# A change to a kernel

A Trainium2 kernel in raw Bass. Each change is traced through the code before it is run; then its result is given, and at the end why.

## The inputs

From the reference program:

~~~python
D_MODEL = 1024
BATCH = 1
SEQ = 256
DEPTH = 2
GRID_W = 64
CTX_LEN = 256
EPS = 1e-6
ROPE_THETA = 10000.0
Q_BLOCK = 128
N_MOD = 6
CHUNK = 128
A_GROUPS = 4
A_WIDTH = 512
A_HEAD = A_WIDTH // A_GROUPS
B_WIDTH = 512
POOL_WINDOWS = (2, 4, 8, 16)
B_GROUP = B_WIDTH // len(POOL_WINDOWS)
AB_IN = 2 * A_WIDTH + B_WIDTH
AB_OUT = A_WIDTH + B_WIDTH
HEAD_DIM = 64
C_HEADS = 8
C_KV_HEADS = 2
C_Q = C_HEADS * HEAD_DIM
C_KV = C_KV_HEADS * HEAD_DIM
D_HEADS = 8
D_NOPE = 64
D_ROPE = 32
D_V = 64
Q_RANK = 384
KV_RANK = 256
OFF_KC = C_Q
OFF_VC = OFF_KC + C_KV
OFF_CQ = OFF_VC + C_KV
OFF_CKV = OFF_CQ + Q_RANK
OFF_KR = OFF_CKV + KV_RANK
CD_IN = OFF_KR + D_ROPE
CD_OUT = C_HEADS * HEAD_DIM + D_HEADS * D_V
D_FF = 2816
N_EXPERTS = 8
TOP_K = 2
D_FF_EXPERT = 2816
kernel_name = "hybrid_diffusion_prefix_trunk"
_drawn_inputs = setup_inputs
def setup_inputs(seed: int = 0) -> dict:
    key = jax.random.key(seed)
    ks = iter(jax.random.split(key, 32))
    n_even = (DEPTH + 1) // 2
    n_odd = DEPTH // 2
    D = D_MODEL
    def nrm(shape, scale):
        return scale * jax.random.normal(next(ks), shape, jnp.float32)
    def gain(shape):
        return 1.0 + 0.1 * jax.random.normal(next(ks), shape, jnp.float32)
    return {
        "x": nrm((BATCH, SEQ, D), 1.0),
        "c": nrm((BATCH, D), 1.0),
        "ctx": nrm((BATCH, CTX_LEN, D), 1.0),
        "c_ctx": nrm((D,), 1.0),
        "ada_w": nrm((DEPTH, D, N_MOD * D), D ** -0.5),
        "ada_b": nrm((DEPTH, N_MOD * D), 0.02),
        "ab_w_in": nrm((n_even, D, AB_IN), D ** -0.5),
        "a_v_gain": gain((n_even, A_WIDTH)),
        "a_w_s": nrm((n_even, A_GROUPS, CHUNK, CHUNK), CHUNK ** -0.5),
        "a_b_s": gain((n_even, A_GROUPS, CHUNK)),
        "b_w_pool": nrm((n_even, len(POOL_WINDOWS), B_GROUP, B_GROUP), B_GROUP ** -0.5),
        "b_scale": gain((n_even, B_WIDTH)),
        "ab_w_out": nrm((n_even, AB_OUT, D), AB_OUT ** -0.5),
        "ffn_w_gate": nrm((n_even, D, D_FF), D ** -0.5),
        "ffn_w_up": nrm((n_even, D, D_FF), D ** -0.5),
        "ffn_w_down": nrm((n_even, D_FF, D), D_FF ** -0.5),
        "cd_w_in": nrm((n_odd, D, CD_IN), D ** -0.5),
        "c_q_gain": gain((n_odd, HEAD_DIM)),
        "c_k_gain": gain((n_odd, HEAD_DIM)),
        "d_cq_gain": gain((n_odd, Q_RANK)),
        "d_ckv_gain": gain((n_odd, KV_RANK)),
        "d_w_uq": nrm((n_odd, Q_RANK, D_HEADS * (D_NOPE + D_ROPE)), Q_RANK ** -0.5),
        "d_w_ukv": nrm((n_odd, KV_RANK, D_HEADS * (D_NOPE + D_V)), KV_RANK ** -0.5),
        "cd_w_out": nrm((n_odd, CD_OUT, D), CD_OUT ** -0.5),
        "moe_router": nrm((n_odd, D, N_EXPERTS), D ** -0.5),
        "moe_w_gate": nrm((n_odd, N_EXPERTS, D, D_FF_EXPERT), D ** -0.5),
        "moe_w_up": nrm((n_odd, N_EXPERTS, D, D_FF_EXPERT), D ** -0.5),
        "moe_w_down": nrm((n_odd, N_EXPERTS, D_FF_EXPERT, D), D_FF_EXPERT ** -0.5),
        "final_gain": gain((D,)),
    }
def setup_inputs(seed=0):
    import zlib
    import numpy as np
    out = dict(_drawn_inputs(seed))
    spreads = {}
    factors = {'c_q_gain': 8.0, 'c_k_gain': 7.016, 'd_cq_gain': 3.794}
    for name, (base, spread) in spreads.items():
        noise = np.random.default_rng([zlib.crc32(name.encode()), seed]).standard_normal(out[name].shape)
        drawn = base * np.exp(spread * noise) if base else spread * noise
        out[name] = __import__('jax').numpy.asarray(drawn.astype(out[name].dtype))
    for name, factor in factors.items():
        out[name] = (out[name] * factor).astype(out[name].dtype)
    return out
~~~

## The kernel

This version passes the check below. Parts that the changes do not touch are left out, as marked.

~~~python
from contextlib import ExitStack
import numpy as np
import concourse.bass as bass
from concourse import mybir
F32 = mybir.dt.float32
F32R = mybir.dt.float32r
I32 = mybir.dt.int32
U32 = mybir.dt.uint32
ALU = mybir.AluOpType
ACT = mybir.ActivationFunctionType
AX = mybir.AxisListType.X
P = 128
D = 1024
KD = D // P
SEQ = 256
NT = 4
EPS = 1e-6
GRID_W = 64
ROPE_THETA = 10000.0
AW = 512
POOL_WINDOWS = (2, 4, 8, 16)
FF = 2816
NE = 8
SLOTS = 128
FEW = SLOTS // 2
CAPS = (SEQ, SLOTS, SLOTS, SLOTS, FEW, FEW, FEW, FEW)
# ... lines 27 to 33 stand in the diff
ZT0 = {2: 0, 4: 256, 5: 512}
CQ0, CKV0, KR0, CDIN = 768, 1152, 1408, 1440
RAW, SPL = 6, 3
SLAB = 2048
FFI = FF // 256
FIRST_SLABS = [("ada0", (cb, h)) for cb in range(4) for h in range(2)]
MIX_STEPS = [[(4, 0)], [(4, 1), (5, 0)], [(5, 1)], [(6, 0), (6, 1)], [(7, 0)], [(7, 1)]]
MIX_SLABS = []
# ... lines 42 to 50 left out
def ffn_order():
    order = [("ffn0", "g"), ("ffn0", "u"), ("ffn1", "g")]
    for i in range(1, FFI):
        order += [(f"ffn{i}", "u"), (f"down{i - 1}", "d")]
        order += [(f"ada{layer}", (cb, h)) for layer, cb in FFN_BLOCKS[i] for h in range(2)]
        order += [(f"ffn{i + 1}", "g")] if i + 1 < FFI else []
    return order + [(f"down{FFI - 1}", "d")]
def first_slab(kind, c):
    return (4 * c + (2 if kind == "u" else 0)) if c < 5 else (20 if kind == "g" else 21)
# ... lines 60 to 74 stand in the diff
            [("cd_in", 1, list(range(6))), ("uq", 1, [0, 1]), ("ukv", 1, [0]),
             ("cd_out", 1, [(h, q) for h in range(2) for q in range(2)])] +
            [("moe", 1, moe_slabs()), ("over", OVER, [(0, s) for s in range(33)])])
def bank_order():
    out = []
    out.append(("start", 1, [("cT", 0)]))
    for cb in range(4):
        out.append(("ada0", 1, [(("m", cb), 5 + cb % 2, (cb, 1)), (("col", cb), 7)]))
    out.append(("ada0", 1, [(("bc", cb, who), 5 + who) for cb in (4, 5) for who in range(2)] + [(("col", cb), b) for cb, b in ((6, 7), (7, 5), (8, 6), (9, 7))]))
    out.append(("norm0", 1, [(k, k % 5) for k in range(8)]))
    out.append(("wsT", 1, [("wsT", 4)]))
    out.append(("ab_in", 1, [((j, t), (4 * j + t) % 5) + ((j,) if t == 3 else ()) for j in range(6) for t in range(NT)]))
    out.append(("ab_s", 1, [(t, t) for t in range(NT)]))
    for g in (0, 1, 2, 3, 4):
        out.append(("ab_pool", 1, [(g, g)] if g < 4 else []))
        out.append(("ab_yb", 1, [(g - 1, (3 + g) % 5)] if g >= 1 else []))
    out.append(("ab_ya", 1, [(g, (3 + g) % 5) for g in range(4)]))
    out.append(("ab_out", 1, [((h, t), (4 * h + t) % 5) + (((h, 1),) if t == 3 else ()) for h in range(2) for t in range(NT)]))
    out.append(("norm1", 1, [(k, k % 5) for k in range(8)]))
    for i in range(FFI):
        out.append((f"ffn{i}", 1, [(("g", 0), 0), (("g", 1), 1, "g"), (("u", 0), 2), (("u", 1), 3, "u")]))
    for i in range(FFI):
        out.append((f"down{i}", 1, [(o, 4 + o % 4) + (("d",) if o == 7 else ()) for o in range(8)]))
        step = i + 1 if i < FFI - 2 else FFI - 1
        for n, (layer, cb) in enumerate(FFN_BLOCKS[step] if i != FFI - 2 else []):
            if cb in GATE_BLOCKS:
                out.append((f"ada{layer}", 1, [(("bc", cb, who), 4 + n + who) for who in range(2 - layer)]))
            else:
                out.append((f"ada{layer}", 1, [(("col", cb), 4 + n)]))
    out.append(("norm2", 1, [(k, k) for k in range(8)]))
    uses = [(j, t) for j in range(6) for t in range(NT) if t >= 2 or j in (2, 4, 5)]
    out.append(("cd_in", 1, [(u, n % 8) + ((u[0],) if u[1] == 3 else ()) for n, u in enumerate(uses)]))
    out.append(("cq", 1, [(b, b) for b in range(3)]))
    out.append(("ckv", 1, [(b, 4 + b) for b in range(2)]))
    out.append(("uq", 1, [((h, a), 2 * h + a) + ((h,) if a else ()) for h in range(2) for a in range(2)]))
    out.append(("ukv", 1, [((t, h), (4 + 2 * t + h) % 8) + ((0,) if (t, h) == (3, 1) else ()) for t in range(NT) for h in range(2)]))
    out.append(("heads", 1, [("kc", 0), (("qc", 0), 1), (("qc", 1), 2), ("kr", 3)] +
                [(("kd", h), 4 + h % 4) for h in range(8)] + [(("qd", h), h % 4) for h in range(4)]))
    att = []
    for i in range(34):
        if i < 32:
            att.append((("s", i), i % 2))
        if 2 <= i:
            att.append((("o", i - 2), 5 + i % 2))
        if 1 <= i < 33:
            att.append((("t", i - 1), 3 + (i - 1) % 2))
    out.append(("att", 1, att))
    out.append(("oT", 1, [(b, b) for b in range(4)]))
    out.append(("cd_out", 1, [((h, a), 4 + 2 * h + a) + (((h, 1),) if a else ()) for h in range(2) for a in range(2)]))
# ... lines 124 to 157 stand in the diff
    for c in range(6):
        more += [(("g", 0, c), c % 2, (0, last_slab("g", c))), (("u", 0, c), 2 + c % 2, (0, last_slab("u", c)))]
        more += [(("t", 0, c - 1), 4 + (c - 1) % 2)] if c else []
    more += [(("d", 0, 0), 6), (("d", 0, 1), 7, (0, 32)), (("t", 0, 5), 5)]
    out.append(("over", OVER, more + scatter(0)))
    return out
def shape_tables():
    f = np.float32
# ... lines 166 to 173 left out
    t["k_slot"] = np.tile(np.stack([np.arange(SLOTS), np.arange(SLOTS) % FEW]).astype(f) + f(1), (P, 1, 1))
    t["k_expert"] = np.tile(np.stack([np.arange(NE), np.array(CAPS), NE - np.arange(NE)]).astype(f), (P, 1, 1))
# ... lines 176 to 185 left out
    cols = np.tile(np.arange(GRID_W), SEQ // GRID_W).astype(f)
    for name, dim in (("k_ropec", 64), ("k_roped", 32)):
        axis = dim // 2
        inv = (f(ROPE_THETA) ** (-np.arange(0, axis, 2, dtype=f) / f(axis))).astype(f)
        ang = np.concatenate([rows[:, None] * inv, cols[:, None] * inv], -1)
# ... lines 191 to 200 left out
    def wait(self, back=0):
        self.eng.wait_ge(self.sem, self.n - back)
def build(nc, a, out):
    slabs, splits_made, directs_made, landed, held = {}, 0, 0, [0] * RAW, []
    for stage, times, keys in slab_order():
        depth = RAW if times == 1 or len(keys) % RAW == 0 else SPL
        assert times == 1 or len(keys) % depth == 0
        slots = [(len(held) + i) % depth for i in range(len(keys))]
        made = []
        for i, key in enumerate(keys):
# ... lines 211 to 215 left out
            slabs[stage, key] = (number, len(keys), slots[i], landed[slots[i]] + slots[:i].count(slots[i]), slots.count(slots[i]),
                                 freed)
        assert len({kind for kind, _ in made}) == 1
        if made[0][0] == "direct":
            directs_made += len(keys)
        else:
            splits_made += times * len(keys)
        landed = [landed[b] + times * slots.count(b) for b in range(RAW)]
        for turn in range(times):
            held += [(kind, number + turn * len(keys)) for kind, number in made]
    banks, at, signals = {}, [0] * 8, [0] * 8
    for stage, times, uses in bank_order():
        per = [sum(u[1] == b for u in uses) for b in range(8)]
        per_signal = [sum(u[1] == b and len(u) == 2 for u in uses) for b in range(8)]
        use, signal = list(at), list(signals)
        for key, b, *closing in uses:
# ... lines 232 to 235 left out
        at = [at[b] + times * per[b] for b in range(8)]
        signals = [signals[b] + times * per_signal[b] for b in range(8)]
    with ExitStack() as ctx:
# ... lines 239 to 245 left out
        X = sb("X", [P, NT, D])
# ... lines 247 to 250 left out
        C4 = sb("C4", [P, KD, 4], F32R)
        cs = sb("cs", [P, 16])
        mrow = sb("mrow", [P, 2, 512])
        modcol = [sb(f"modcol{i}", [P, 4, KD, 2]) for i in range(2)]
# ... lines 255 to 267 left out
        gateM = sb("gateM", [P, D])
        ps = [ctx.enter_context(nc.psum_tensor(f"bank{i}", [P, 512], F32)) for i in range(8)]
        zone = ExitStack()
        gates = [sb(f"gate_rows{w}", [P, 2, D], into=zone) for w in range(2)]
        Hhi = sb("Hhi", [P, KD, 512], F32R, zone)
        Hlo = sb("Hlo", [P, KD, 512], F32R, zone)
# ... lines 274 to 290 left out
        yacc = sb("yacc", [P, NT, D], into=free1)
# ... lines 292 to 296 left out
        gates1 = sb("gates1", [P, 2, D], into=zone1)
        H1hi = sb("H1hi", [P, KD, 512], F32R, zone1)
        H1lo = sb("H1lo", [P, KD, 512], F32R, zone1)
# ... lines 300 to 302 left out
        kv = sb("kv", [P, NT, D], into=zone1)
# ... lines 304 to 307 left out
        sb("gates1_again", [P, 2, D], into=zone2)
# ... lines 309 to 314 left out
        sb("gates1_third", [P, 2, D], into=zone3)
        oTh = sb("oTh", [P, KD, 256], F32R, zone3)
        oTl = sb("oTl", [P, KD, 256], F32R, zone3)
        zone3.close()
        zone4 = ExitStack()
        h2h = sb("h2h", [P, 2, D], F32R, zone4)
        h2l = sb("h2l", [P, 2, D], F32R, zone4)
        H3h = sb("H3h", [P, KD, 256], F32R, zone4)
        H3l = sb("H3l", [P, KD, 256], F32R, zone4)
        xg = sb("xg", [P, KD, 256], F32R, zone4)
# ... lines 325 to 328 left out
        hah = sb("hah", [P, 2, 256], F32R, zone4)
        hal = sb("hal", [P, 2, 256], F32R, zone4)
# ... lines 331 to 352 left out
        router = sb("router", [P, KD, NE], into=zone4)
        fgain = sb("fgain", [P, D], into=zone4)
        zone5 = ExitStack()
        h2T = sb("h2T", [P, KD, 256], into=zone5)
        xnM = sb("xnM", [P, 2, D], into=zone5)
# ... lines 358 to 369 left out
        hi_ready, slab_used = sem("hi_ready"), sem("slab_used")
# ... lines 371 to 395 left out
        heavy_hi_done, heavy_lo_done, few_silu, zeroed = (sem(n_) for n_ in (
            "heavy_hi_done", "heavy_lo_done", "few_silu", "zeroed"))
# ... lines 398 to 401 left out
        def load(sp, stage, key, src, it=0):
            _, per, slot, _, _, freed = slabs[stage, key]
# ... lines 404 to 409 left out
            _, k, f = src.shape
# ... lines 411 to 418 left out
        def split_hi(act, stage, key, size=SLAB, it=0):
            n0, per, slot, use, uses, _ = slabs[stage, key]
            act.wait_ge(raw_in[slot], 16 * (use + 1) + it * (16 * uses))
# ... lines 422 to 424 left out
        def split_lo(dve, stage, key, size=SLAB, it=0):
            n0, per, slot, _, _, _ = slabs[stage, key]
# ... lines 427 to 429 left out
        def slab(pe, stage, key, shape, it=0):
            n0, per = slabs[stage, key][:2]
            there = n0 // SPL + 1 + it * (per // SPL)
            pe.wait_ge(lo_ready[n0 % SPL], there)
            return view(hi[n0 % SPL], shape), view(lo[n0 % SPL], shape)
        def bank(pe, stage, key, it=0):
            b, r, per = banks[stage, key][:3]
            if r:
                pe.wait_ge(bank_emptied[b], r + it * per)
            return ps[b]
        def filled(ins, stage, key):
            assert banks[stage, key][5] is None
            ins.then_inc(bank_full[banks[stage, key][0]], 1)
        def full(eng, stage, key, it=0, lag=0):
            b, _, _, r, per, closing = banks[stage, key]
            if closing is None:
# ... lines 446 to 452 left out
        def await_emptied(eng, stage, key, it=0, lag=0):
            b, r, per = banks[stage, key][:3]
            eng.wait_ge(bank_emptied[b], r + 1 - lag * per + it * per)
        def product(pe, dst, lh, ll, rh, rl, first, last):
            nc.tensor.matmul(dst, lh, rh, start=first, stop=False, skip_group_check=True)
            nc.tensor.matmul(dst, lh, rl, start=False, stop=False, skip_group_check=True)
            return nc.tensor.matmul(dst, ll, rh, start=False, stop=last, skip_group_check=True)
# ... lines 460 to 473 left out
        def slab_size(stage, key):
            return {"uq": 3 * 384, "cd_in": 8 * min(256, CDIN - 256 * key) if stage == "cd_in" else 0}.get(stage, SLAB)
# ... lines 476 to 489 left out
        def expert_slabs(w):
            s = []
            for c in range(5):
                for kind in "gu":
                    for q in range(2):
                        s.append((kind, c, slice(4 * q, 4 * q + 4), slice(512 * c, 512 * c + 512)))
            s += [(kind, 5, slice(0, 8), slice(2560, 2816)) for kind in "gu"]
            s += [("d", j, slice(2 * j, 2 * j + 2), slice(0, D)) for j in range(11)]
            return s
        ES = expert_slabs(0)
# ... lines 500 to 503 left out
        def turned_by(s):
            return 5 if s == 24 else next((c - 1 for c in range(1, 6) if s == first_slab("u", c)), None)
        def chunk_of(kind, s):
            return next((c for c in range(6) if s == first_slab(kind, c) + (1 if c < 5 else 0)), None)
        block = ctx.enter_context(nc.Block())
        @block.sync
        def _(sp):
            def ada(layer, key):
# ... lines 512 to 521 left out
                load(sp, f"ada{layer}", key, columns(a["ada_w"][layer], slice(4 * h, 4 * h + 4), 512 * cb, 512 * cb + 512))
# ... lines 523 to 531 left out
            for stage, key in FIRST_SLABS + MIX_SLABS:
                if stage == "ab_in":
                    load(sp, stage, key, columns(a["ab_w_in"][0], slice(0, 8), 256 * key, 256 * key + 256))
                elif stage == "ab_out":
                    h, q = key
                    load(sp, stage, key, columns(a["ab_w_out"][0], slice(4 * q, 4 * q + 4), 512 * h, 512 * h + 512))
# ... lines 538 to 549 left out
            for j in range(6):
                load(sp, "cd_in", j, columns(a["cd_w_in"][0], slice(0, 8), 256 * j, min(256 * j + 256, CDIN)))
            for h in range(2):
                load(sp, "uq", h, columns(a["d_w_uq"][0], slice(0, 3), 384 * h, 384 * h + 384))
            load(sp, "ukv", 0, columns(a["d_w_ukv"][0], slice(0, 2), 0, D))
            for h in range(2):
                for q in range(2):
                    load(sp, "cd_out", (h, q), columns(a["cd_w_out"][0], slice(4 * q, 4 * q + 4), 512 * h, 512 * h + 512))
            mw = {k: a[n][0].rearrange("e (k p) f -> e p k f", p=P)
                  for k, n in (("g", "moe_w_gate"), ("u", "moe_w_up"), ("d", "moe_w_down"))}
            def light(stage, w, s, e, it):
                kind, _, ks, fs = ES[s]
# ... lines 562 to 565 left out
            for kind, n in MOE:
                if kind == "hg":
                    load(sp, "moe", (kind, n), mw["g"][bass.ds(heaviest, 1), :, :, 256 * n:256 * n + 256].rearrange("e p k f -> p (e k) f"))
                elif kind == "hu":
                    load(sp, "moe", (kind, n), mw["u"][bass.ds(heaviest, 1), :, :, 256 * n:256 * n + 256].rearrange("e p k f -> p (e k) f"))
                elif kind == "hd":
# ... lines 572 to 588 left out
        def _(act):
# ... lines 590 to 594 left out
            def splits(stage, *keys, it=0, size=SLAB):
                for key in keys:
# ... lines 597 to 614 left out
            def norm(i, layer, kinds):
# ... lines 616 to 618 left out
                for k in range(8):
# ... lines 620 to 622 left out
                    for who in ((1, 0) if i < 3 else (0,)):
                        cols = slice(256 * (1 - who), 256 * (2 - who)) if i < 3 else slice(0, 256)
                        ins = nc.scalar.activation(ht[:, k % 2, cols] if i < 3 else h2T[:, k, :], b[:, cols], ACT.Identity,
# ... lines 626 to 811 left out
            def heavy_silu(n):
                b = full(act, "moe", ("hg", n))
                if n:
                    await_emptied(act, "moe", ("hu", n - 1))
                emptied(nc.scalar.activation(hsg, b[:], ACT.Silu), "moe", ("hg", n))
            def heavy_hi(n):
                await_emptied(act, "moe", ("hu", n))
                if n:
                    full(act, "moe", ("hd", n - 1, 3))
                nc.scalar.activation(hah[:], ham.rearrange("p (k s) -> p k s", k=2), ACT.Copy).then_inc(heavy_hi_done, 1)
            for p in range(len(MOE) + SPL):
# ... lines 823 to 825 left out
                if w == "hg":
                    heavy_silu(s)
                if w == "hu":
                    heavy_hi(s)
                if (w, s) == ("hu", 0):
# ... lines 831 to 835 left out
                if w in LIGHT:
                    few = CAPS[w] == FEW
                    if chunk_of("g", s) is not None:
                        (few_copy if few else silu_e)(*(("g",) if few else ("moe",)), w, chunk_of("g", s))
                    if chunk_of("u", s) is not None and few:
# ... lines 841 to 845 left out
                    if w + 1 < NE and CAPS[w + 1] == SLOTS:
# ... lines 847 to 850 left out
                    elif w + 1 < NE and s in (23, 26):
                        gathered_few(w + 1, "xh" if s == 23 else "xl")
# ... lines 853 to 856 left out
                if w in LIGHT and CAPS[w] == FEW and turned_by(s) is not None:
                    few_gate(w, turned_by(s))
                w, s = back(p, 1)
                if w in LIGHT and CAPS[w] == FEW and turned_by(s) is not None:
# ... lines 861 to 889 left out
        def _(dve):
            chain = Count(dve, dve_chain)
            V = nc.vector
            def splits(stage, *keys, it=0, size=SLAB):
                for key in keys:
# ... lines 895 to 899 left out
            def inverse_root(i, parts):
                for p_, (dst, src, n_) in enumerate(parts):
                    ins = V.tensor_scalar(dst, src, 1.0 / n_, EPS, ALU.mult, ALU.add)
                    if p_ < len(parts) - 1:
# ... lines 904 to 906 left out
            def normalise(i):
                tiles = NORM_TILES[i]
                dve.wait_ge(sumsq[i], len(tiles))
                cols = (slice(None), slice(tiles[0], 4), slice(0, 1))
                inverse_root(i, [(rstd[cols], ssq[cols], D)])
                chain.mark(V.reciprocal(rstd[cols], root[cols]))
# ... lines 913 to 919 left out
            def residual(stage, key, n_, t, gate, tmp, ready):
                h = key[0]
                cols = slice(512 * h, 512 * h + 512)
# ... lines 923 to 925 left out
                emptied(V.tensor_tensor(tmp, b[:], gate[:, cols], ALU.mult), stage, key)
                await_emptied(dve, stage, key)
                V.tensor_tensor(X[:, t, cols], X[:, t, cols], tmp, ALU.add).then_inc(ready, 1)
# ... lines 929 to 942 left out
            def direct(layer, cb, h):
                number, _, slot, use, _, _ = slabs[f"ada{layer}", (cb, h)]
# ... lines 945 to 1015 left out
            for t in range(NT):
                b = full(dve, "ab_s", t)
                for g in range(4):
                    cols = slice(g * P, (g + 1) * P)
                    ins = V.scalar_tensor_tensor(out=u[:, t, cols], in0=b[:, cols], scalar=bs_col[:, g:g + 1], in1=u[:, t, cols],
# ... lines 1021 to 1100 left out
            for o in range(8):
                t, cols = o % 4, slice(512 * (o // 4), 512 * (o // 4) + 512)
                add_down(10, [o])
                await_emptied(dve, "down10", o)
                chain.mark(V.tensor_tensor(yacc[:, t, cols], yacc[:, t, cols], gates[int(t < 2)][:, 1, cols], ALU.mult))
                chain.wait()
                V.tensor_tensor(X[:, t, cols], X[:, t, cols], yacc[:, t, cols], ALU.add).then_inc(x_ready[1], 1)
# ... lines 1108 to 1140 left out
            for n_, (stage, b_, cols, col) in enumerate(COMPRESSED):
                await_emptied(dve, stage, b_)
                hi_lo(H1hi[:, col, 0:cols], H1lo[:, col, 0:cols], X[:, 0, (n_ % 2) * 512:(n_ % 2) * 512 + cols], cqn_ready)
# ... lines 1144 to 1233 left out
            for h in range(2):
                for k in range(4 * h, 4 * h + 4):
                    await_emptied(dve, "norm3", k)
                hi_lo(H3h[:, 4 * h:4 * h + 4, :], H3l[:, 4 * h:4 * h + 4, :], h2T[:, 4 * h:4 * h + 4, :], h3_ready)
# ... lines 1238 to 1277 left out
            def place(w):
                rows = slot_rows if CAPS[w] == SLOTS else few_rows
# ... lines 1280 to 1282 left out
            for b_ in range(4):
                b = full(dve, "route", ("back", b_))
                dve.wait_ge(h2_hi, b_ + 1)
                cols = slice((b_ % 2) * 512, (b_ % 2 + 1) * 512)
                emptied(V.tensor_tensor(h2l[:, b_ // 2, cols], b[:], h2h[:, b_ // 2, cols].bitcast(F32), ALU.subtract),
# ... lines 1288 to 1360 left out
                emptied(V.tensor_tensor(amt[:, c % 2, 0:n_], b[:, n_:2 * n_], sgt[:, c % 2, 0:n_], ALU.mult), "moe", ("t", w, c))
# ... lines 1362 to 1365 left out
                                aT[:, 4 * c:4 * c + n_, FEW:P].bitcast(F32), ALU.subtract).then_inc(turned_lo, 1)
            def heavy_product(n):
                await_emptied(dve, "moe", ("hg", n))
                b = full(dve, "moe", ("hu", n))
                if n:
                    dve.wait_ge(heavy_lo_done, n)
                emptied(V.tensor_tensor(ham, b[:], hsg, ALU.mult), "moe", ("hu", n))
# ... lines 1373 to 1382 stand in the diff
            def gate_of(w):
                return lambda t: gate_r[:, t, w:w + 1]
            for p in range(len(MOE) + SPL):
                w, s = back(p)
                if w == "hu":
                    heavy_product(s)
                if p < len(MOE):
                    split_lo(dve, "moe", MOE[p])
                if w == "hu":
                    heavy_lo(s)
                if w == "hd":
                    heavy_add(s, range(2))
                if back(p, 1)[0] == "hd":
                    heavy_add(back(p, 1)[1], range(2, 4))
                if w in LIGHT:
                    few = CAPS[w] == FEW
                    if not few and chunk_of("u", s) is not None:
# ... lines 1400 to 1412 left out
                    if (w, s) == (3, 22):
                        V.tensor_copy(xg[:, :, P:P + FEW], zeros[:].unsqueeze(1).to_broadcast([P, KD, FEW])).then_inc(zeroed, 1)
                    if (w, s) == (3, 32):
                        V.tensor_copy(aT[:, :, P:P + FEW], zeros[:].unsqueeze(1).to_broadcast([P, 22, FEW])).then_inc(zeroed, 1)
                if w in LIGHT and CAPS[w] == FEW and turned_by(s) is not None:
                    few_product(w, turned_by(s))
                w, s = back(p, 1)
                if w in LIGHT and CAPS[w] == FEW and turned_by(s) is not None:
# ... lines 1421 to 1456 left out
            inverse_root(6, [(rstd[:, 0:2, 0:1], ssq[:, 0:2, 0:1], D)])
# ... lines 1458 to 1463 left out
        def _(pe):
            T = nc.tensor
            def used(ins):
                ins.then_inc(slab_used, 1)
            def columns_of(cb):
# ... lines 1469 to 1473 left out
                filled(ins, "ada0", ("col", cb))
            def rows_of(cb, h):
                b = bank(pe, "ada0", ("m", cb)) if h == 0 else ps[banks["ada0", ("m", cb)][0]]
                wh, wl = slab(pe, "ada0", (cb, h), (4, 512))
                for k in range(4):
                    T.matmul(b[0:4, :], C4[:, 4 * h + k, :], wh[:, k, :], start=(h == 0 and k == 0), stop=False)
                    ins = T.matmul(b[0:4, :], C4[:, 4 * h + k, :], wl[:, k, :], start=False, stop=(h == 1 and k == 3))
                used(ins)
            def spread(layer, cb):
                st, sums = f"ada{layer}", acc[:, DIRECT.index((layer, cb)) % 2, :, :]
                rows_done(pe, layer, cb)
                if cb in GATE_BLOCKS:
                    for who in range(2 - layer):
                        filled(T.matmul(bank(pe, st, ("bc", cb, who))[:], ones[:], sums[:, who, :], start=True, stop=True),
# ... lines 1488 to 1494 left out
                filled(ins, st, ("col", cb))
            def norm(i):
                tiles = NORM_TILES[i]
                pe.wait_ge(xn_ready[i], len(tiles))
                for k in range(8):
# ... lines 1500 to 1502 left out
                    filled(ins, f"norm{i}", k)
            def project(stage, keys, blocks, tiles, left, bank_of, ready=None):
                k0 = 0
                for s_, (key, width) in enumerate(keys):
                    wh, wl = slab(pe, stage, key, (blocks, width))
                    for t in tiles:
                        b = bank(pe, stage, bank_of(t)) if s_ == 0 else ps[banks[stage, bank_of(t)][0]]
                        for k in range(blocks):
# ... lines 1511 to 1513 left out
                            ins = product(pe, b[:, 0:width], lh, ll, wh[:, k, :], wl[:, k, :], s_ == 0 and k == 0,
                                          s_ == len(keys) - 1 and k == blocks - 1)
                        if s_ == len(keys) - 1 and t != tiles[-1]:
                            filled(ins, stage, bank_of(t))
                    used(ins)
# ... lines 1519 to 1523 left out
            filled(T.transpose(bank(pe, "start", "cT")[:, 0:29], crows[:], ident[0:29, 0:29]), "start", "cT")
# ... lines 1525 to 1538 left out
            filled(ins, "wsT", "wsT")
# ... lines 1540 to 1543 left out
            for t in range(NT):
# ... lines 1545 to 1548 left out
                filled(ins, "ab_s", t)
            def pool(g):
# ... lines 1551 to 1557 left out
                filled(ins, "ab_pool", g)
            def yb(g):
                await_emptied(pe, "ab_pool", g)
                filled(T.matmul(bank(pe, "ab_yb", g)[:], wpool[:, g, :], pooledT[:, g % 2, :], start=True, stop=True), "ab_yb", g)
# ... lines 1562 to 1566 left out
            for g in range(4):
# ... lines 1568 to 1571 left out
                filled(ins, "ab_ya", g)
# ... lines 1573 to 1581 left out
            def hidden(kind, i):
                wh, wl = slab(pe, f"ffn{i}", kind, (8, 256))
                for b_ in range(2):
                    b = bank(pe, f"ffn{i}", (kind, b_))
                    for k in range(KD):
                        if kind == "g" and i == 0 and b_ == 0:
                            pe.wait_ge(h_ready[1], k + 1)
                        cols = slice(b_ * P, (b_ + 1) * P)
                        ins = product(pe, b[:], wh[:, k, cols], wl[:, k, cols], Hhi[:, k, :], Hlo[:, k, :], k == 0, k == KD - 1)
                    if b_ == 0:
                        filled(ins, f"ffn{i}", (kind, b_))
# ... lines 1593 to 1595 left out
                used(ins)
            def down(i):
                pe.wait_ge(ff_ready, i * 2 + 2)
                wh, wl = slab(pe, f"down{i}", "d", (2, D))
                for o in range(8):
                    t, h = o % 4, o // 4
                    b = bank(pe, f"down{i}", o)
                    for k in range(2):
                        cols, toks = slice(512 * h, 512 * h + 512), slice(t * P, (t + 1) * P)
                        ins = product(pe, b[:], acth[:, i % 2, k, toks], actl[:, i % 2, k, toks], wh[:, k, cols],
                                      wl[:, k, cols], k == 0, k == 1)
                    if o < 7:
                        filled(ins, f"down{i}", o)
                used(ins)
# ... lines 1610 to 1625 left out
            for b_ in range(3):
# ... lines 1627 to 1629 left out
                filled(ins, "cq", b_)
            for b_ in range(2):
# ... lines 1632 to 1635 left out
                filled(ins, "ckv", b_)
# ... lines 1637 to 1639 left out
            wh, wl = slab(pe, "ukv", 0, (2, D))
            for t in range(NT):
                for h in range(2):
                    b = bank(pe, "ukv", (t, h))
                    for k in range(2):
                        toks, cols = slice(t * P, (t + 1) * P), slice(512 * h, 512 * h + 512)
                        ins = product(pe, b[:], H1hi[:, 4 + k, toks], H1lo[:, 4 + k, toks], wh[:, k, cols], wl[:, k, cols],
                                      k == 0, k == 1)
                    if (t, h) != (3, 1):
                        filled(ins, "ukv", (t, h))
            used(ins)
# ... lines 1651 to 1654 left out
            filled(ins, "heads", "kc")
            for i in range(2):
# ... lines 1657 to 1661 left out
                filled(ins, "heads", ("qc", i))
# ... lines 1663 to 1666 left out
            filled(ins, "heads", "kr")
            for h in range(8):
# ... lines 1669 to 1672 left out
                filled(ins, "heads", ("kd", h))
            pe.wait_ge(rope_ready, 2)
            for i in range(4):
# ... lines 1676 to 1680 left out
                filled(ins, "heads", ("qd", i))
            for key in ["kc", "kr"] + [("qc", i) for i in range(2)] + [("kd", h) for h in range(8)] + [("qd", i) for i in range(4)]:
                await_emptied(pe, "heads", key)
            for i in range(34):
                if i < 32:
                    br, h, a_ = unit(i)
                    toks = slice(a_ * P, (a_ + 1) * P)
                    rows = slice(64 * (h // 4), 64 * (h // 4) + 64)
                    q_, k_ = (qdT[0:96, h, toks], kdT[0:96, h, :]) if br else (qcT[rows, h % 4, toks], kcT[rows, :])
                    filled(T.matmul(bank(pe, "att", ("s", i))[:], q_, k_, start=True, stop=True), "att", ("s", i))
                if 2 <= i:
# ... lines 1692 to 1701 left out
                    filled(ins, "att", ("o", i - 2))
                if 1 <= i < 33:
# ... lines 1704 to 1707 left out
                    filled(ins, "att", ("t", i - 1))
            for i in (30, 31):
                await_emptied(pe, "att", ("o", i))
            for b_ in range(4):
# ... lines 1712 to 1716 left out
                filled(ins, "oT", b_)
# ... lines 1718 to 1726 left out
            for t in range(2):
                for k in range(KD):
                    ins = T.matmul(b[:, t * NE:(t + 1) * NE], h2T[:, k, t * P:(t + 1) * P], router[:, k, :],
                                   start=(k == 0), stop=(k == KD - 1))
            filled(ins, "route", "logits")
            for b_ in range(4):
# ... lines 1733 to 1736 left out
                filled(ins, "route", ("back", b_))
# ... lines 1738 to 1743 left out
            filled(T.matmul(b[:, 8:16], tri, chosen[:, 1, :], start=False, stop=True), "route", "cum")
            def gather_rows(stage, part, w, h, par, it=0):
                src = h2h if part == "xh" else h2l
# ... lines 1747 to 1752 left out
                filled(ins, stage, (part, w, h))
            def gather_few(part, w):
                src = h2h if part == "xh" else h2l
                b = bank(pe, "moe", (part, w))
                for k in range(KD):
                    for t in range(2):
                        ins = T.matmul(b[:, k * FEW:(k + 1) * FEW], src[:, t, k * P:(k + 1) * P], Pm[:, w % 2, t, 0:FEW],
                                       start=(t == 0), stop=(t == 1))
                filled(ins, "moe", (part, w))
            def gather_places(stage, w, par, it=0):
                b = bank(pe, stage, ("pt", w), it)
# ... lines 1764 to 1774 stand in the diff
                        kk = q * blocks + k
                        ins = product(pe, b[:, 0:n_], xg[:, kk, 0:P], xg[:, kk, P:2 * P], wh[:, k, :], wl[:, k, :],
                                      kk == 0, kk == KD - 1)
                    used(ins)
            def few_features(kind, w, c, only):
                n_ = 512 if c < 5 else 256
# ... lines 1781 to 1786 stand in the diff
                        kk = q * blocks + k
                        T.matmul(b[:, 0:n_], xg[:, kk, 0:P], wh[:, k, :], start=(kk == 0), stop=False, skip_group_check=True)
                        ins = T.matmul(b[:, 0:n_], xg[:, kk, FEW:FEW + P], wl[:, k, :], start=False, stop=(kk == KD - 1),
                                       skip_group_check=True)
                    used(ins)
            def turn(st, w, c, it=0):
                await_emptied(pe, st, ("u", w, c), it)
                b = bank(pe, st, ("t", w, c), it)
                for j in range(4 if c < 5 else 2):
                    ins = T.transpose(b[:, j * P:(j + 1) * P], ame[:, c % 2, j * P:(j + 1) * P], ident[:])
                filled(ins, st, ("t", w, c))
            def few_turn(w, c):
# ... lines 1799 to 1801 left out
                b = bank(pe, "moe", ("t", w, c))
                for i, src in enumerate((sge, ame)):
                    for j in range(n_):
                        c0 = (i * n_ + j) * FEW
                        ins = T.matmul(b[:, c0:c0 + FEW], src[:, c % 2, j * P:(j + 1) * P], pair[:], start=True, stop=True)
                filled(ins, "moe", ("t", w, c))
            def down_e(st, w, it=0):
# ... lines 1809 to 1814 stand in the diff
                        await_emptied(pe, st, ("t", w, (2 * j + 1) // 4), it)
                    wh, wl = slab(pe, st, (w, 22 + j), (2, D), it)
                    for h in range(2):
                        for k in range(2):
                            kk, cols = 2 * j + k, slice(512 * h, 512 * h + 512)
                            if few:
                                T.matmul(out_banks[h][:], aT[:, kk, 0:P], wh[:, k, cols], start=(kk == 0), stop=False, skip_group_check=True)
                                ins = T.matmul(out_banks[h][:], aT[:, kk, FEW:FEW + P], wl[:, k, cols], start=False, stop=(kk == 21),
                                               skip_group_check=True)
                            else:
                                ins = product(pe, out_banks[h][:], aT[:, kk, 0:P], aT[:, kk, P:2 * P], wh[:, k, cols], wl[:, k, cols],
                                              kk == 0, kk == 21)
                        if j == 10 and h == 0:
                            filled(ins, st, ("d", w, 0))
                    used(ins)
# ... lines 1830 to 1838 left out
                    if CAPS[w + 1] == SLOTS:
                        if j in (0, 1):
                            gather_rows("moe", "xh", w + 1, j, (w + 1) % 2)
                        if j in (3, 4):
                            gather_rows("moe", "xl", w + 1, j - 3, (w + 1) % 2)
                    elif j in (1, 4):
                        gather_few("xh" if j == 1 else "xl", w + 1)
                    if j == 5:
                        gather_places("moe", w + 1, (w + 1) % 2)
            def scatter(st, w, par, it=0):
                for o in range(4):
                    t, h = o // 2, o % 2
# ... lines 1851 to 1877 stand in the diff
                else:
                    keys = ("xl", w), ("pt", w)
                for key in keys:
                    await_emptied(pe, st, key, it)
            pe.wait_ge(h3_ready, 2)
# ... lines 1883 to 1893 stand in the diff
                        for part in ("xh", "xl"):
                            for h in range(2):
                                gather_rows("moe", part, 1, h, 1)
                        gather_places("moe", 1, 1)
                    if c == 0:
                        arrived("moe", w)
                        if w == 4:
                            pe.wait_ge(zeroed, 1)
                    parts = 2 if c < 5 else 1
                    for kind, only in (("g", range(parts)), ("u", range(1)), ("u", range(1, parts))):
                        if few and only:
                            few_features(kind, w, c, only)
                        elif only:
                            features("moe", kind, w, c, only=only)
                        if (kind, only) != ("u", range(1)):
                            continue
                        if c and few:
# ... lines 1911 to 1918 stand in the diff
                        scatter("moe", w - 1, (w - 1) % 2)
                if w == 4:
                    pe.wait_ge(zeroed, 2)
                down_e("moe", w)
            for h in range(2):
                await_emptied(pe, "moe", ("d", NE - 1, h))
            scatter("tail", NE - 1, (NE - 1) % 2)
            pe.wait_ge(routed, 1)
            with pe.Fori(0, OVER) as j:
                more = pe.value_load(over_i[0:1, 0, bass.ds(j, 1)], min_val=0, max_val=NE)
                with pe.If(more > 0):
                    pe.wait_ge(over_p_ready, j * 2 + 2)
                    for part in ("xh", "xl"):
# ... lines 1932 to 1943 left out
                    scatter("over", 0, 0, j)
# ... lines 1945 to 1947 left out
def kernel(**inputs):
# ... lines 1949 to 1953 left out
    given.update(shape_tables())
    for name, value in given.items():
        arrays[f"in_{name}_dram"] = value
        args[name] = nc.dram_tensor(f"in_{name}_dram", value.shape, mybir.dt.from_np(value.dtype), kind="ExternalInput").ap()
    out = nc.dram_tensor("out_0_dram", (1, SEQ, D), F32, kind="ExternalOutput").ap()
# ... lines 1959 to 1961 left out
~~~

## The check

Each version is built for the chip and then run in the instruction-level simulator with its race detector on. The run must end, and the outputs must be finite and agree with the reference within bounds. A version can fail by a data race, a semaphore race, a deadlock, NaN or inf, wrong values, a read of memory that it has not written, or a refusal by the build. The simulator fills memory that was never written with NaN and refuses most reads of bytes that still belong to an earlier tile. The race detector takes semaphore waits and drains, with what follows from them, as order. Queue order serves between TensorE's matmuls and transposes, except in the row-tile case below; on another engine it does not order a compute instruction's write after an earlier compute instruction's read, whatever the distance. It also counts as data races, when nothing orders them, two engines on one PSUM bank and 32-partition quadrant, reads included; two matmuls from different row tiles of one tiling mode into one bank and quadrant; and two Pool instructions in which different Q7 cores both read or both write the same 16 partitions, the cores being counted from each operand's start partition. A wait on an engine's compute instruction covers its earlier compute instructions. Most reads of SBUF or PSUM bytes last written under another tensor's name are refused, padding included.

## Change 1, to the kernel above

~~~diff
--- before.py
+++ after.py
@@ -27,7 +27,9 @@
 LIGHT = range(1, NE)
 OVER = 3
 CHUNKS = FF // 256
-HEAVY_AT = {(1, 0): 0, (4, 1): 1, (4, 3): 2, (4, 4): 3, (5, 1): 4, (5, 3): 5, (5, 4): 6, (6, 1): 7, (6, 3): 8, (7, 1): 9, (7, 3): 10}
+HEAVY_POINTS = [(w, s) for w in range(4, NE) for s in (5, 9, 13, 17, 20, 23, 27, 31)]
+HEAVY_BEFORE = {(1, 0): [("hg", 0), ("hu", 0)], (1, 3): [("hd", 0)]}
+HEAVY_BEFORE.update({at: [(kind, n)] for at, (n, kind) in zip(HEAVY_POINTS, [(n, k) for n in range(1, CHUNKS) for k in ("hg", "hu", "hd")])})
 GATE_BLOCKS = (4, 5, 10, 11)
 KIND = {0: 0, 1: 1, 3: 2, 4: 3}
 CD_TILES = [range(4) if j in (2, 4, 5) else range(2, 4) for j in range(6)]
@@ -60,15 +62,8 @@
 def moe_slabs():
     order = []
     for w in LIGHT:
-        for c in range(6):
-            n = HEAVY_AT.get((w, c))
-            parts = 2 if c < 5 else 1
-            order += [("hg", n), ("hu", n)] if n is not None else []
-            order += [(w, first_slab("g", c) + q) for q in range(parts)]
-            order += [(w, first_slab("u", c))]
-            order += [("hd", n)] if n is not None else []
-            order += [(w, first_slab("u", c) + q) for q in range(1, parts)]
-        order += [(w, 22 + j) for j in range(11)]
+        for s in range(33):
+            order += HEAVY_BEFORE.get((w, s), []) + [(w, s)]
     return order
 def slab_order():
     return ([(stage, 1, [key]) for stage, key in FIRST_SLABS + MIX_SLABS + ffn_order()] +
@@ -124,34 +119,49 @@
     out.append(("norm3", 1, [(k, k) for k in range(8)]))
     out.append(("route", 1, [("logits", 0), ("cum", 1), (("back", 0), 2), (("back", 1), 3), (("back", 2), 4),
                              (("back", 3), 5)]))
-    def gather(w, banks_):
+    def gather(w):
         if CAPS[w] == SLOTS:
-            keys = [("xh", w, 0), ("xh", w, 1), ("xl", w, 0), ("xl", w, 1), ("pt", w)]
-        else:
-            keys = [("xh", w), ("xl", w), ("pt", w)]
-            banks_ = banks_[0], banks_[2], banks_[4]
-        return list(zip(keys, banks_))
+            return dict(zip([("xh", w, 0), ("xh", w, 1), ("xl", w, 0), ("xl", w, 1), ("pt", w)], (4, 5, 6, 7, 1) if w == 1 else (0, 2, 1, 3, 4)))
+        return {("xh", w): 0, ("xl", w): 2, ("pt", w): 4}
     def scatter(w):
         return [(("y", w, o), 4 + o) for o in range(4)]
     def last_slab(kind, c):
         return first_slab(kind, c) + (1 if c < 5 else 0)
-    def heavy_in(n, c):
-        return [(("hg", n), c % 2, ("hg", n)), (("hu", n), 2 + c % 2, ("hu", n))]
-    def heavy_out(n, c):
-        return [(("hd", n, o), (6, 7, 4 + c % 2, 5 - c % 2)[o]) + ((("hd", n),) if o == 3 else ()) for o in range(4)]
+    def heavy(w, s):
+        uses = []
+        for kind, n in HEAVY_BEFORE.get((w, s), []):
+            if kind == "hd":
+                fourth = {23: 2, 27: 0, 31: 2}.get(s, 6)
+                uses += [(("hd", n, o), (1, 3, 5, fourth)[o]) + ((("hd", n),) if o == 3 else ()) for o in range(4)]
+            else:
+                uses.append(((kind, n), 1 if kind == "hg" else 3, (kind, n)))
+        return uses
     moe = []
     for w in LIGHT:
-        for c in range(6):
-            n = HEAVY_AT.get((w, c))
-            moe += heavy_in(n, c) if n is not None else []
-            moe += gather(1, (4, 5, 6, 7, 1)) if (w, c) == (1, 0) else []
-            moe.append((("g", w, c), c % 2, (w, last_slab("g", c))))
-            moe.append((("u", w, c), 2 + c % 2, (w, last_slab("u", c))))
-            moe += [(("t", w, c - 1), 4 + (c - 1) % 2)] if c else []
-            moe += heavy_out(n, c) if n is not None else []
-            moe += scatter(w - 1) if c == 0 and w > 1 else []
-        moe += [(("d", w, 0), 6), (("d", w, 1), 7, (w, 32)), (("t", w, 5), 5)]
-        moe += gather(w + 1, (0, 2, 1, 3, 4)) if w + 1 < NE else []
+        two = CAPS[w] == SLOTS
+        coming = gather(w + 1) if w + 1 < NE else {}
+        arrives = {22: ("xh", 0), 23: ("xh", 1), 25: ("xl", 0), 26: ("xl", 1)} if w + 1 < NE and CAPS[w + 1] == SLOTS else {23: ("xh",), 26: ("xl",)}
+        for s in range(33):
+            moe += heavy(w, s)
+            if (w, s) == (1, 0):
+                moe += list(gather(1).items())
+            for c in range(6):
+                if s == first_slab("g", c):
+                    moe.append((("g", w, c), c % 2 if two else 0, (w, last_slab("g", c))))
+                if s == first_slab("u", c):
+                    moe.append((("u", w, c), 2 + (c % 2 if two else 0), (w, last_slab("u", c))))
+                    moe += [(("t", w, c - 1), 4 + ((c - 1) % 2 if two else 0))] if c else []
+            if s == 3 and w > 1:
+                moe += scatter(w - 1)
+            if s == 22:
+                moe += [(("d", w, 0), 6), (("d", w, 1), 7, (w, 32))]
+            if s == 24:
+                moe.append((("t", w, 5), 5 if two else 4))
+            if coming and s in arrives:
+                key = (arrives[s][0], w + 1) + arrives[s][1:]
+                moe.append((key, coming[key]))
+            if coming and s == 27:
+                moe.append((("pt", w + 1), coming["pt", w + 1]))
     out.append(("moe", 1, moe))
     out.append(("tail", 1, scatter(NE - 1)))
     more = [(("xh", 0, 0), 0), (("xh", 0, 1), 2), (("xl", 0, 0), 1), (("xl", 0, 1), 3), (("pt", 0), 4)]
@@ -1373,10 +1383,13 @@
             def heavy_lo(n):
                 dve.wait_ge(heavy_hi_done, n + 1)
                 V.tensor_tensor(hal[:], ham.rearrange("p (k s) -> p k s", k=2), hah[:].bitcast(F32), ALU.subtract).then_inc(heavy_lo_done, 1)
+            heavy_down_in = {n: w for (w, _), parts in HEAVY_BEFORE.items() for kind, n in parts if kind == "hd"}
             def heavy_add(n, outs):
                 for o in outs:
                     t, h = o // 2, o % 2
                     b = full(dve, "moe", ("hd", n, o))
+                    if n:
+                        await_emptied(dve, "moe", ("y", heavy_down_in[n] - 1, o))
                     y = yM[:, t, 512 * h:512 * h + 512]
                     emptied(V.scalar_tensor_tensor(out=y, in0=b[:], scalar=gate_r[:, t, 0:1], in1=y, op0=ALU.mult, op1=ALU.add),
                             "moe", ("hd", n, o))
@@ -1764,11 +1777,40 @@
                 for t in range(2):
                     ins = T.transpose(b[:, t * P:(t + 1) * P], Pm[:, par, t, :].bitcast(F32), ident[:])
                 filled(ins, stage, ("pt", w))
+            def heavy_features(kind, n):
+                b = bank(pe, "moe", (kind, n))
+                wh, wl = slab(pe, "moe", (kind, n), (KD, 256))
+                for b_ in range(2):
+                    for k in range(KD):
+                        cols = slice(b_ * P, (b_ + 1) * P)
+                        ins = product(pe, b[:, 256 * b_:256 * b_ + 256], wh[:, k, cols], wl[:, k, cols], H3h[:, k, :], H3l[:, k, :],
+                                      k == 0, k == KD - 1)
+                used(ins)
+            def heavy_down(n):
+                pe.wait_ge(heavy_lo_done, n + 1)
+                wh, wl = slab(pe, "moe", ("hd", n), (2, D))
+                for o in range(4):
+                    t, h = o // 2, o % 2
+                    b = bank(pe, "moe", ("hd", n, o))
+                    for k in range(2):
+                        toks, cols = slice(t * P, (t + 1) * P), slice(512 * h, 512 * h + 512)
+                        ins = product(pe, b[:], hah[:, k, toks], hal[:, k, toks], wh[:, k, cols], wl[:, k, cols], k == 0, k == 1)
+                    if o < 3:
+                        filled(ins, "moe", ("hd", n, o))
+                used(ins)
+            def heavy_before(w, s):
+                for kind, n in HEAVY_BEFORE.get((w, s), []):
+                    if kind == "hd":
+                        heavy_down(n)
+                    else:
+                        heavy_features(kind, n)
             def features(st, kind, w, c, it=0, only=None):
                 n_ = 512 if c < 5 else 256
                 b = bank(pe, st, (kind, w, c), it)
                 parts = 2 if c < 5 else 1
                 for q in range(parts) if only is None else only:
+                    if st == "moe" and first_slab(kind, c) + q:
+                        heavy_before(w, first_slab(kind, c) + q)
                     blocks = KD // parts
                     wh, wl = slab(pe, st, (w, first_slab(kind, c) + q), (blocks, n_), it)
                     for k in range(blocks):
@@ -1781,6 +1823,7 @@
                 b = bank(pe, "moe", (kind, w, c))
                 parts = 2 if c < 5 else 1
                 for q in only:
+                    heavy_before(w, first_slab(kind, c) + q)
                     blocks = KD // parts
                     wh, wl = slab(pe, "moe", (w, first_slab(kind, c) + q), (blocks, n_))
                     for k in range(blocks):
@@ -1809,6 +1852,8 @@
                 out_banks = [bank(pe, st, ("d", w, h), it) for h in range(2)]
                 few = st == "moe" and CAPS[w] == FEW
                 for j in range(11):
+                    if st == "moe":
+                        heavy_before(w, 22 + j)
                     if few:
                         pe.wait_ge(turned_lo, 6 * (w - 4) + (2 * j + 1) // 4 + 1)
                     else:
@@ -1851,27 +1896,6 @@
                     b = bank(pe, st, ("y", w, o), it)
                     T.matmul(b[:], PT[:, par, t, :], yeh[:, h, :], start=True, stop=False)
                     filled(T.matmul(b[:], PT[:, par, t, :], yel[:, h, :], start=False, stop=True), st, ("y", w, o))
-            def heavy_features(kind, n):
-                b = bank(pe, "moe", (kind, n))
-                wh, wl = slab(pe, "moe", (kind, n), (KD, 256))
-                for b_ in range(2):
-                    for k in range(KD):
-                        cols = slice(b_ * P, (b_ + 1) * P)
-                        ins = product(pe, b[:, 256 * b_:256 * b_ + 256], wh[:, k, cols], wl[:, k, cols], H3h[:, k, :], H3l[:, k, :],
-                                      k == 0, k == KD - 1)
-                used(ins)
-            def heavy_down(n):
-                pe.wait_ge(heavy_lo_done, n + 1)
-                wh, wl = slab(pe, "moe", ("hd", n), (2, D))
-                for o in range(4):
-                    t, h = o // 2, o % 2
-                    b = bank(pe, "moe", ("hd", n, o))
-                    for k in range(2):
-                        toks, cols = slice(t * P, (t + 1) * P), slice(512 * h, 512 * h + 512)
-                        ins = product(pe, b[:], hah[:, k, toks], hal[:, k, toks], wh[:, k, cols], wl[:, k, cols], k == 0, k == 1)
-                    if o < 3:
-                        filled(ins, "moe", ("hd", n, o))
-                used(ins)
             def arrived(st, w, it=0):
                 if st == "over" or CAPS[w] == SLOTS:
                     keys = ("xl", w, 1), ("pt", w)
@@ -1883,11 +1907,8 @@
             for w in LIGHT:
                 few = CAPS[w] == FEW
                 for c in range(6):
-                    n = HEAVY_AT.get((w, c))
-                    if n is not None:
-                        heavy_features("hg", n)
-                        heavy_features("hu", n)
                     if (w, c) == (1, 0):
+                        heavy_before(1, 0)
                         for b_ in range(4):
                             await_emptied(pe, "route", ("back", b_))
                         pe.wait_ge(p_ready, 2)
@@ -1911,8 +1932,6 @@
                             few_turn(w, c - 1)
                         elif c:
                             turn("moe", w, c - 1)
-                        if n is not None:
-                            heavy_down(n)
                     if c == 0 and w > 1:
                         for h in range(2):
                             await_emptied(pe, "moe", ("d", w - 1, h))
~~~

### Trace

**Step 1, the hunks.**
1. Tables: `HEAVY_AT` is replaced by `HEAVY_POINTS` and `HEAVY_BEFORE`.
2. `moe_slabs`: the heavy slabs go before named (w, s).
3. `bank_order`: experts with 64 slots use bank 0 for g, 2 for u, 4 for t. Heavy takes 1, 3, 5 and a fourth bank.
4. `heavy_add` gains a DVE wait on y of the previous expert.
5. `heavy_features` and `heavy_down` move up, and `heavy_before` is new.
6. `features`, `few_features` and `down_e` call `heavy_before`.
7. The main PE loop loses its heavy calls, except `heavy_before(1, 0)`.

**Step 2, the table.** `CHUNKS` is 2816//256 = 11, so chunks 1..10 by three kinds give 30 entries against 32 points. By hand: hg1 (4,5), hu1 (4,9), hd1 (4,13), hg2 (4,17), hu2 (4,20), hd2 (4,23), hg3 (4,27), hu3 (4,31), hd3 (5,5), hd4 (5,17), hd5 (5,27), hd6 (6,9), hd7 (6,20), hd8 (6,31), hd9 (7,13), hg10 (7,17), hu10 (7,20), hd10 (7,23). Chunk 0 sits at (1,0) and (1,3). All 33 heavy slabs appear once, and the slab total is 33 + 231 = 264, as before.

**Step 3, does PE use slabs in `moe_slabs` order?** `slab_used` is a count, so any swap breaks `full` on closing keys. At (1,0), PE runs `heavy_before(1, 0)` and then `features` skips s = 0 through `and first_slab(kind, c) + q`. For u, c = 0, q = 1 the slab is 3, so hd0 comes before it, which is the list's order. In `few_features` each q calls first, and s = 0 has no entry for w ≥ 4. `down_e` calls with 22 + j. For c = 5 the slabs are 20 and 21, one call each. `only=range(1,1)` is empty and skipped. The orders agree for the first, middle and last items. The "over" stage is excluded by `st == "moe"`; `few_features` serves only "moe".

**Step 4, per-bank order, w = 1.** PE: hg0 bank 1, hu0 bank 3, gather(1) 4, 5, 6, 7, 1, g bank 0, u bank 2, then hd0 in 1, 3, 5, 6, then g(1,1) bank 1. `bank_order` emits `heavy(w, s)` before the others at each s, and gives the same sequence in each bank. From s = 22 the gathers after slabs 22, 23, 25, 26 and pt after 27 match `j in (0, 1)`, `(3, 4)` and `j == 5`.

**Step 5, per-bank order, w ≥ 4.** PE's scatter stands after the kind loop of c = 0, thus after slab 3. The table puts it at s == 3, and slab 4 opens nothing in banks 4 to 7. Bank 4: y0 at 3, t0..t4 after 6, 10, 14, 18, 21, t5 at 24, pt at 27. The call of `few_turn` for c = 5 is left out; `turned_by(24)` being 5 agrees with the table. Bank 5: y1, then hd. Bank 6: y2, hd at 5..20, d0 at 22. After 22 the fourth bank is 2 at s = 23 (u5 before, xl after 26), 0 at s = 27 (xh after 23) and 2 at s = 31 (xl after 26). In `few_features`, `bank` for g5 is awaited before `heavy_before(w, 20)`, but bank 0 is not one of heavy's there. No bank sees a swapped use.

**Step 6, an accumulation group interrupted.** hg1 at (4,5) falls between q = 0 and q = 1 of g(4,1), whose bank is 0. The Trainium skill's PSUM page says a first matmul clears the bits of its own bank only. Heavy goes to bank 1. hd2 at 23 interrupts d in 6 and 7, and uses 1, 3, 5, 2. The partial sums are kept. In a heavy bank the second half's start clears bits while the first half is finished, so nothing is lost.

**Step 7, does single buffering of g and u lock up?** g(w,c) ends at slab 4c+1 and ACT empties it at the step whose `back(p)` is that slab, three entries later. PE waits before 4c+4, with 4c+3 used. ACT at that step needs only the slab three back. The tight case is u4 (ends at 19) against u5 (slab 21): ACT's step carries slab 21's split, which needs slab 19 used. That is satisfied before PE stops. t in bank 4: t4 after 21, t5 after 24; DVE reaches `few_product(w, 4)` once 21 is used. No cycle.

**Step 8, heavy's handshake.** hd waits `heavy_lo_done, n + 1`, given by DVE at the step hu + 3. The shortest distances are hu0, 0, 1, 2, hd0 and hu2, 20, 21, 22, hd2: DVE needs only hu used. hah is rewritten after `full(act, "moe", ("hd", n - 1, 3))`, and hal after `heavy_hi_done`. ham follows `heavy_lo_done, n`. These are the same guards, and still closed.

**Step 9, yM.** Two DVE instructions on the same bytes of one tile, one of them a write, need a wait or an explicit drain between them; the Trainium skill's Vector page says the DRAIN does not make a same-engine read after a write safe. heavy_add(n) after heavy_add(n-1): DVE's `full` follows PE's wait on `heavy_lo_done` n+1, which covers DVE's earlier adds. heavy_add after y: o = 0 is in bank 1 while y0 to y3 are in banks 4 to 7, so the wait for its own bank no longer orders them. The new `await_emptied(dve, "moe", ("y", heavy_down_in[n] - 1, o))` does. Every hd with n ≥ 1 lies at s ≥ 5, after scatter(w-1), so the named y is the latest. y after heavy_add: hd8 at (6,31) is added by the steps carrying (7,0) and (7,1). PE's wait on `lo_ready` for slab (7,2) covers them before the scatter after 3. Ordered.

**Step 10, can that wait hang DVE on itself?** hd3 stands between (5,4) and (5,5). If the y(4) additions were issued at `back(p)` of (5,5) or later, heavy_add(3) would wait for instructions behind it, and PE would also stand at bank 5. The old layout put hd no earlier than after slab 6, so it does not prove the point. The y addition lines are left out. The scatter comes right after slab 3, so an addition at 3 or 4 is natural and enough. This remains open.

**Step 11, the rest.** Names: `HEAVY_BEFORE` is defined after `NE` and `CHUNKS`, and the comprehension for `heavy_down_in` binds w and n rightly, n = 0 being skipped by `if n`. No new tile or space arises. The moved functions have unchanged bodies. ACT's `(w, s) == ("hu", 0)` branch still meets hg0, hu0, (1,0) in a row.

**Step 12, weighing.** Slab order, bank order, handshakes and yM ordering close. The riskiest new access is heavy_add's read of yM after the y additions, closed by the new `await_emptied`. What could fail is a hang if unseen y additions come later than slab (5,4). The forecast is a pass, with deadlock as the main alternative.

Verdict before the run: it passes the check (chance of passing: 76 in 100).

### Result

The version passed the check. It also gave the right result on a Trainium2 chip.

## Why change 1 passed

A near version failed with a data race:

~~~text
RaceCondition: Single-core race (core 0)
READ(X) without proper synchronization with prior op WRITE(X) which is DVE instruction #1219, but this READ is only synchronized with DVE instructions through #1218.
Prior Instruction I-6759 : DVE TensorScalarPtr wait:S[bank_full7]>=28 out=[dt.float32@X_set+1536:[[4096, 128], [1, 512]]] in=[dt.float32@bank7_set:[[512, 128], [1, 512]], dt.float32@gate_r_set+12:[[16, 128], [1, 1]], dt.float32@X_set+1536:[[4096, 128], [1, 512]]] op0=AluOpType.mult reverse0=False op1=AluOpType.add reverse1=False apply_transpose=False is_tensor_scalar_addr=False is_scalar_tensor_tensor=True is_tensor_tensor_scan=False negate_second_output=False  update:S[bank_emptied7]++1
[cut]
~~~

From that version to this one:

~~~diff
--- before.py
+++ after.py
@@ -1384,8 +1384,11 @@
                 dve.wait_ge(heavy_hi_done, n + 1)
                 V.tensor_tensor(hal[:], ham.rearrange("p (k s) -> p k s", k=2), hah[:].bitcast(F32), ALU.subtract).then_inc(heavy_lo_done, 1)
+            heavy_down_in = {n: w for (w, _), parts in HEAVY_BEFORE.items() for kind, n in parts if kind == "hd"}
             def heavy_add(n, outs):
                 for o in outs:
                     t, h = o // 2, o % 2
                     b = full(dve, "moe", ("hd", n, o))
+                    if n:
+                        await_emptied(dve, "moe", ("y", heavy_down_in[n] - 1, o))
                     y = yM[:, t, 512 * h:512 * h + 512]
                     emptied(V.scalar_tensor_tensor(out=y, in0=b[:], scalar=gate_r[:, t, 0:1], in1=y, op0=ALU.mult, op1=ALU.add),
~~~

In `heavy_add(n, outs)` DVE reads and rewrites `y = yM[...]`, which the additions of the scattered rows `("y", w - 1, o)` also wrote. The rule is the check's: the race detector takes semaphore waits and drains, with what follows from them, as order, and DVE's queue order is none; the Trainium skill's Vector page says of the chip that the DRAIN does not make a same-engine read after a write safe.

In the starting kernel `heavy_out` gave o = 0 and o = 1 banks 6 and 7. PE's wait for bank 7 to be emptied therefore covered y3 before o = 1, 2 and 3 were filled, and bank 6 (y2) covered y0 for o = 0. The new banks `(1, 3, 5, fourth)` never include 7.

The near version's message fits this. The prior write reads bank 7 into `X_set+1536` (t = 1, h = 1, so o = 3) with scalar `gate_r_set+12` (t = 1, expert 4), so it is the addition of `("y", 4, 3)`. The cut reader is likely `heavy_add(3, ...)` at o = 3: hd3 stands before (5, 5), its fourth bank is 6, and bank 6's release proves y2 only, which matches "through #1218". Here `await_emptied(dve, "moe", ("y", heavy_down_in[n] - 1, o))` waits for expert 4's y3 itself.

The trace in hindsight. The forecast was right. Step 9 decided it: it saw that the bank waits no longer order y and named the new DVE wait. It used o = 0 as its example; the message points to o = 3, bank 7 against bank 6. Step 10, "The old layout put hd no earlier than after slab 6", is false: `HEAVY_AT` (1, 0) put hd0 after `first_slab("u", 0)`, slab 2. Slab 6 is the earliest only for n ≥ 1. Step 8's list of the shortest distances is incomplete: hu7 at (6, 17) to hd7 at (6, 20) and hu10 at (7, 20) to hd10 at (7, 23) also have just three slabs between them, and the same argument covers them. Step 10 also guessed at the left-out y additions; the pass settles that the wait does not hang. Steps 5 and 7 rested in part on left-out lines (`few_turn`, the emptying code), and the pass settles those orders too.

To carry over. When a change moves accumulator banks, list which bank waits had also ordered same-engine reads and writes of the SBUF tile they feed. For each tile part, check that a wait on the last earlier writer or on a later compute instruction of its engine, or a drain, remains.
